# A change to a kernel

A Trainium2 kernel in Tile. Each change is traced through the code before it is run; then its result is given, and at the end why.

## The inputs

From the reference program:

~~~python
D_MODEL = 1024
BATCH = 1
SEQ = 2048
DEPTH = 1
HEAD_DIM = 64
D_MIX = D_MODEL
D_CONV = D_MIX // 2
D_ATTN = D_MIX - D_CONV
N_HEADS = D_ATTN // HEAD_DIM
CONV_WIDTH = 3
DILATED_BRANCHES = ((128, 1), (512, 4), (2048, 16))
BLOCK = 128
D_FF = ((-(-8 * D_MODEL // 3) + 255) // 256) * 256
D_IN = 3 * D_CONV + 3 * D_ATTN
EPS = 1e-6
kernel_name = "hybrid_shortconv_dilated_swa_swiglu"
_drawn_inputs = setup_inputs
def setup_inputs(seed: int = 0) -> dict:
    key = jax.random.key(seed)
    ks = jax.random.split(key, 13)
    f32 = jnp.float32
    def gain(k_, n):
        return 1.0 + 0.05 * jax.random.normal(k_, (DEPTH, n), f32)
    return {
        "x": jax.random.normal(ks[0], (BATCH, SEQ, D_MODEL), f32),
        "g_mix": gain(ks[1], D_MODEL),
        "w_in": jax.random.normal(ks[2], (DEPTH, D_MODEL, D_IN), f32) * D_MODEL ** -0.5,
        "conv_w": jax.random.normal(ks[3], (DEPTH, CONV_WIDTH, D_CONV), f32) * CONV_WIDTH ** -0.5,
        "g_q": gain(ks[4], HEAD_DIM),
        "g_k": gain(ks[5], HEAD_DIM),
        "g_conv_out": gain(ks[6], D_CONV),
        "g_attn_out": gain(ks[7], D_ATTN),
        "w_out": jax.random.normal(ks[8], (DEPTH, D_MIX, D_MODEL), f32) * D_MIX ** -0.5,
        "g_ffn": gain(ks[9], D_MODEL),
        "w_gate": jax.random.normal(ks[10], (DEPTH, D_MODEL, D_FF), f32) * D_MODEL ** -0.5,
        "w_up": jax.random.normal(ks[11], (DEPTH, D_MODEL, D_FF), f32) * D_MODEL ** -0.5,
        "w_down": jax.random.normal(ks[12], (DEPTH, D_FF, D_MODEL), f32) * D_FF ** -0.5,
    }
def setup_inputs(seed=0):
    import zlib
    import numpy as np
    out = dict(_drawn_inputs(seed))
    spreads = {}
    factors = {}
    for name, (base, spread) in spreads.items():
        noise = np.random.default_rng([zlib.crc32(name.encode()), seed]).standard_normal(out[name].shape)
        drawn = base * np.exp(spread * noise) if base else spread * noise
        out[name] = __import__('jax').numpy.asarray(drawn.astype(out[name].dtype))
    for name, factor in factors.items():
        out[name] = (out[name] * factor).astype(out[name].dtype)
    return out
~~~

## The kernel

This version passes the check below. Parts that the changes do not touch are left out, as marked.

~~~python
from contextlib import ExitStack, nullcontext
from itertools import chain, islice
import math
import concourse.bass as bass
import concourse.tile as tile
from concourse import mybir
from concourse.masks import make_identity
F32 = mybir.dt.float32
F16 = mybir.dt.float16
I32 = mybir.dt.int32
AF = mybir.ActivationFunctionType
ALU = mybir.AluOpType
AX = mybir.AxisListType
PSUM = bass.MemoryType.PSUM
DRAM = bass.MemoryType.DRAM
P = 128
S = 2048
D = 1024
KC = D // P
NT = S // P
# ... lines 21 to 23 left out
HD = 64
EPS = 1e-6
class Builder:
# ... lines 27 to 87 left out
    def gains(self, pool, parts, tag, shift):
# ... lines 89 to 91 left out
        for ap in parts:
            n = ap.shape[0] // P
# ... lines 94 to 98 left out
    def weights(self, cols, ux, dst=None, raw=None):
        nc = self.nc
        C = sum(ap.shape[1] for ap in cols)
# ... lines 102 to 104 left out
        for ap in cols:
            n = ap.shape[1]
# ... lines 107 to 116 left out
        sg = self.wsm.tile([P, KC], F32, name="w_sg")
        nc.vector.tensor_scalar_mul(sg, self.g_in[0], s)
        for k in range(KC):
            nc.scalar.activation(wh[:, k], raw[:, k], AF.Copy, scale=sg[:, k:k + 1])
            nc.vector.scalar_tensor_tensor(wl[:, k], raw[:, k], sg[:, k:k + 1], wh[:, k], op0=ALU.mult, op1=ALU.subtract)
# ... lines 122 to 127 left out
    def spill_pair(self, cols, ux, dst, un):
        nc = self.nc
        raws = []
        for ap in cols:
            raw = self.wraw.tile([P, KC, 256], F32, name="wraw")
            nc.sync.dma_start(raw, ap.rearrange("(c p) n -> p c n", p=P))
            raws.append(raw)
        s, u = self.pow2(self.wsm, self.vmax(*(r.rearrange("p k c -> p (k c)") for r in raws)), "w", 13, 13)
        nc.vector.tensor_tensor(un, u, ux, op=ALU.mult)
        sg = self.wsm.tile([P, 4], F32, name="w_sg")
        nc.vector.tensor_scalar(sg, self.g_out[0][:, 4:8], s, 2.0 ** -9, op0=ALU.mult, op1=ALU.mult)
        for i, raw in enumerate(raws):
            wh = self.wsp.tile([P, KC, 256], F16, name="wh")
            wl = self.wsp.tile([P, KC, 256], F16, name="wl")
            for k, f in [(slice(0, 4), s)] + [(4 + k, sg[:, k:k + 1]) for k in range(4)]:
# ... lines 143 to 150 left out
        mm = self.nc.tensor.matmul
        for k in ks:
            self.pe = mm(ps, lhsT=lh(k), rhs=rh(k), start=k == ks[0], stop=False)
            mm(ps, lhsT=lh(k), rhs=rl(k), start=False, stop=False)
            mm(ps, lhsT=ll(k), rhs=rh(k), start=False, stop=k == ks[-1])
            yield
    def transpose(self, out, in_):
        return self.nc.sync.dma_start_transpose(out=out, in_=in_)
    def run(self):
        tc, nc, A = self.tc, self.nc, self.A
        with ExitStack() as ctx:
            cp = ctx.enter_context(tc.tile_pool(name="const", bufs=1))
            self.cp = cp
            dr = self.dr = ctx.enter_context(tc.tile_pool(name="dram", bufs=1, space=DRAM))
            self.d_ya = dr.tile([P, 4, S], F32, name="d_ya")
            self.d_v = [dr.tile([2, S, 2 * HD + 2], F16, name=f"d_v{g}") for g in range(4)]
            self.d_u = [[dr.tile([S, self.W], F32, name=f"d_u{h}_{b}") for b in range(2)] for h in range(H)]
            self.d_wo = [dr.tile([P, 2, KC, 512], F16, name=f"d_wo{g}") for g in range(2)]
            self.d_y = dr.tile([S, 512], F32, name="d_y")
            self.d_x1 = dr.tile([S, D], F32, name="d_x1")
            self.d_h = dr.tile([S // 2, 7, 2 * 512], F16, name="d_h")
            self.d_wd = [dr.tile([P, NF // 2, 2, 512], F16, name=f"d_wd{n}") for n in range(7)]
            self.d_a = dr.tile([P, NF, S], F32, name="d_a")
# ... lines 174 to 180 stand in the diff
            self.wq = ctx.enter_context(tc.tile_pool(name="wq", bufs=2))
            with ExitStack() as c1:
                e = c1.enter_context
                self.psmm = e(tc.tile_pool(name="psmm", bufs=3, space=PSUM))
                self.qk = e(tc.tile_pool(name="qk", bufs=2))
                self.mixer(c1)
                self.fs = ctx.enter_context(tc.tile_pool(name="fs", bufs=1, side="right"))
                self.fw = ctx.enter_context(tc.tile_pool(name="fw", bufs=15, side="right"))
                self.gs = ctx.enter_context(tc.tile_pool(name="gs", bufs=2, side="right"))
                self.psg = ctx.enter_context(tc.tile_pool(name="psg", bufs=4, space=PSUM, side="right"))
                self.out_b()
            self.ffn()
        self.otherwise()
    def setup(self):
        nc, A, cp = self.nc, self.A, self.cp
        self.g_in = self.gains(cp, [A["g_mix"][0]], "gin", 0)
        make_identity(nc, self.ident32)
        nc.vector.memset(self.ones, 1.0)
        for i, b in enumerate(self.SHIFTS):
            nc.vector.memset(self.eps[:, i:i + 1], 4.0 ** -b * EPS)
        nc.scalar.square(self.ones, self.ones)
        self.yamax = cp.tile([P, 16], F32, name="yamax")
        self.ssa = cp.tile([P, NT], F32, name="ssa")
        self.uq = cp.tile([P, 5], F32, name="uq")
        self.uo = self.uoa = cp.tile([P, 2], F32, name="uo")
        self.ga = cp.tile([P, 2, 4], F32, name="ga")
        self.rau = cp.tile([P, 2, NT], F32, name="rau")
        self.wc = cp.tile([P, 4, 3], F32, name="convw")
        for t in range(3):
            nc.scalar.dma_start(self.wc[:, :, t], A["conv_w"][0, t].rearrange("(c p) -> p c", p=P))
    def norm(self, i, xt, hl):
# ... lines 212 to 214 left out
        for j in range(n):
            nc.sync.dma_start(xt[j], self.A["x"][0][(i + j) * P:(i + j + 1) * P])
            nc.scalar.activation(hl[j][:, 0], xt[j], AF.Square, accum_out=ss[:, j:j + 1])
        r = self.rnorm(self.nxs, ss, n, D, f"nx{n}", self.XS)
        for j in range(n):
            h, l = hl[j][:, 0], hl[j][:, 1]
# ... lines 221 to 223 left out
            for q in range(2):
                self.sp = self.transpose(self.x[c][q][:, :, t], hl[j][:, q])
    def conv_steps(self, j, W, before=None, scratch=None):
# ... lines 227 to 234 left out
        for c in range(S // NC):
# ... lines 236 to 250 left out
            w1 = own[:, 0:2] if own is not None else pair(c, "qT").rearrange("p (a b) -> p a b", a=2)
# ... lines 252 to 262 left out
            else:
                nc.scalar.copy(cu[:, 0:2], prev[:, NC:NC + 2])
# ... lines 265 to 301 left out
    def conv_end(self, g):
        nc, cp = self.nc, self.cp
        o = slice(8 * g, 8 * g + 8)
        s, u = self.pow2(cp, self.vmax(self.yamax[:, o]), f"ya{g}", 13 - 9, 13 - 9)
        nc.vector.tensor_scalar_mul(self.ga[:, g], self.g_out[0][:, 0:4], s)
        v = cp.tile([P, 8], F32, name=f"cv_v{g}")
        nc.vector.tensor_scalar(v, self.ssa[:, o], 1.0 / 512, EPS, op0=ALU.mult, op1=ALU.add)
        r = self.rsqrt(cp, v, 8, f"cvr{g}")
        for m in range(2):
            nc.vector.tensor_scalar(self.rau[:, m, o], r, u, self.uoa[:, m:m + 1], op0=ALU.mult, op1=ALU.mult)
    def mixer(self, ctx):
# ... lines 313 to 316 left out
        with tc.tile_pool(name="keep", bufs=1) as self.keep:
            self.in_and_conv()
            self.attention()
    def in_and_conv(self):
        tc, nc, A = self.tc, self.nc, self.A
        w_in, w_out = A["w_in"][0], A["w_out"][0]
        self.d_wq = [self.dr.tile([P, 2, KC, 384], F16, name=f"d_wq{g}") for g in range(5)]
        with ExitStack() as c:
# ... lines 325 to 327 left out
            xp = self.xp = e(tc.tile_pool(name="nx", bufs=6))
# ... lines 329 to 334 left out
            ux = self.cp.tile([P, 1], F32, name="ux")
# ... lines 336 to 344 left out
            def norm(i, n):
                two = self.qk.tile([P, 2, D], F32, name="qT") if i <= 6 < i + n else None
# ... lines 347 to 350 left out
            for m in range(4):
                spills.append(lambda m=m: self.spill([w_in[:, o + m * P:o + (m + 1) * P] for o in (1536, 2048, 2560)], ux,
                                                     self.d_wq[m], self.uq[:, m:m + 1]))
            spills.append(lambda: self.spill(cols(3), ux, self.d_wq[4], self.uq[:, 4:5]))
            for m in range(2):
                spills.append(lambda m=m: self.spill_pair([w_out[:, 256 * q:256 * (q + 1)] for q in (2 * m, 2 * m + 1)],
                                                          self.g_out[1], self.d_wo[m], self.uo[:, m:m + 1]))
            for j in range(3):
# ... lines 359 to 372 left out
                if j == 1:
                    self.g_out = self.gains(self.cp, [A["g_conv_out"][0], A["g_attn_out"][0]], "gout", 9)
                n = -1
                for step in self.conv_steps(j, W, before):
# ... lines 377 to 379 left out
                    if j < 2 and n == (6, 2)[j]:
                        t1 = self.wq.tile([P, 2, KC, 384], F16, name="wq")
                        with tc.issue_after(self.dve.ins), tc.issue_after(self.sp.ins):
                            u1 = self.weights(cols(j + 1), ux, dst=(t1[:, 0], t1[:, 1]))[2]
                    elif n in ((9, 11), (5, 8, 11), (3, 8))[j]:
                        with tc.issue_after(self.sp.ins):
# ... lines 386 to 392 left out
    def attention(self):
        tc = self.tc
        with ExitStack() as c:
# ... lines 396 to 398 left out
            self.up = e(tc.tile_pool(name="up", bufs=1))
            self.at = e(tc.tile_pool(name="at", bufs=1))
            self.pools(e)
            self.attention_pairs()
    def attention_pairs(self):
# ... lines 404 to 427 left out
        sts = [dict() for _ in range(4)]
        for n, _ in enumerate(self.qkv_steps(0, sts[0])):
# ... lines 430 to 432 left out
        for g in range(4):
            a = self.attn_steps(g, sts[g])
            p = self.qkv_steps(g + 1, sts[g + 1]) if g < 3 else tail
# ... lines 436 to 439 left out
            for n, _ in enumerate(a):
                marks.append(self.pe_av.ins)
# ... lines 442 to 447 left out
    def tail_steps(self):
        nc, cp = self.nc, self.cp
# ... lines 450 to 476 left out
    def out_a(self, p):
# ... lines 478 to 484 left out
        xk = self.qk.tile([P, 2, D], F32, name="kb" if p % 2 else "qT")
# ... lines 486 to 492 left out
        for j in range(2):
# ... lines 494 to 506 left out
            self.x1[p].append(x1)
    def out_b(self):
        tc, nc, A = self.tc, self.nc, self.A
        with ExitStack() as c:
            e = c.enter_context
            op = self.op = e(tc.tile_pool(name="op", bufs=1))
            self.g_ffn = self.gains(self.cp, [A["g_ffn"][0]], "gffn", 0)
            self.u_ffn = self.cp.tile([P, 1], F32, name="u_ffn")
# ... lines 515 to 517 left out
            def prep(p):
# ... lines 519 to 521 left out
                for j in range(2):
                    tt = slice((p + 8 * j) * P, (p + 8 * j + 1) * P)
                    nc.sync.dma_start(yb[:, j, 0:512 - HD], self.d_y[tt, 0:512 - HD])
                ss = self.wsm.tile([P, 2, 2], F32, name="op_ss")
                hl = yh[:, p % 2]
# ... lines 527 to 529 left out
                for q, cs in enumerate((slice(0, cut), slice(cut, 512)) if p < 1 else (slice(0, 512),)):
                    for j in range(2):
                        nc.scalar.activation(hl[:, j, 0, cs], yb[:, j, cs], AF.Square, accum_out=ss[:, q, j:j + 1])
# ... lines 533 to 536 left out
                for j in range(2):
                    nc.scalar.activation(hl[:, j, 0], yb[:, j], AF.Copy, scale=r[:, j:j + 1])
                    nc.vector.scalar_tensor_tensor(hl[:, j, 1], yb[:, j], r[:, j:j + 1], hl[:, j, 0], op0=ALU.mult,
                                                   op1=ALU.subtract)
                    self.sp = self.transpose(mt[:, :, :, j].rearrange("p q k t -> p (q k) t"), hl[:, j].rearrange("p q c -> p (q c)"))
                return mt
            def tiles(p, mt):
# ... lines 544 to 547 left out
                for j in range(2):
# ... lines 549 to 558 left out
                    xs.append(xn)
# ... lines 560 to 568 left out
                for src, q, n in ((xs[0].rearrange("p (a b) -> p a b", a=2), 0, 2), (b22.unsqueeze(1), 2, 1),
                                  (t[:, 0:2], 3, 2), (t[:, 2:4], 5, 2)):
                    o = op.tile([P, n, 2, 512], F16, name=f"hl{q}", bufs=2 if n < 2 else 1)
                    nc.scalar.copy(o[:, :, 0], src)
# ... lines 573 to 577 left out
            for p in range(8):
                nx = prep(p + 1) if p < 7 else None
# ... lines 580 to 582 left out
                for n in {5: (0, 5), 6: (4, 1)}.get(p, ()):
                    with tc.issue_after(self.sp.ins):
                        self.ffn_load(self.big, n, 0, self.TAG[n])
                tiles(p, mt)
                mt = nx
                if p in (3, 5):
                    with tc.issue_after(self.dve.ins), tc.issue_after(self.act.ins), tc.issue_after(self.sp.ins):
                        self.Wn.append(self.left(A[("w_gate", "w_up")[len(self.Wn)]][0], 0))
# ... lines 591 to 598 left out
    def wsplit(self, x, s=None):
        w = self.fw.tile([P, 2, 4, P], F16, name="w")
        if s is None:
            self.nc.scalar.copy(w[:, 0], x)
# ... lines 603 to 607 left out
    def left(self, w, f):
# ... lines 609 to 616 left out
        sg = self.wsm.tile([P, KC], F32, name="w_sg")
        nc.vector.tensor_scalar_mul(sg, self.g_ffn[0], s)
        for k in range(KC):
            nc.scalar.activation(raw[:, k], raw[:, k], AF.Copy, scale=sg[:, k:k + 1])
# ... lines 621 to 655 left out
    def ffn(self):
# ... lines 657 to 659 left out
        with ExitStack() as c:
# ... lines 661 to 663 left out
            fp = e(tc.tile_pool(name="fd", bufs=1))
            amax = fp.tile([P, NP, 8], F32, name="amax")
            self.wpow = fp.tile([P, NP], F32, name="wpow")
            with ExitStack() as c2:
# ... lines 668 to 689 left out
                for f in range(NP):
                    W = Wn
                    for cc in range(2):
# ... lines 693 to 705 left out
                        sg = {}
                        def fin(x, ij, src):
                            if x == 0:
                                t = gp.tile([P, 512], F32, name="sg", bufs=4)
                                nc.scalar.activation(t, src, AF.Silu, scale=ug)
                                sg[ij] = t
                            else:
                                a = gp.tile([P, 512], F32, name="a", bufs=3)
                                nc.vector.scalar_tensor_tensor(a, src, uu, sg[ij], op0=ALU.mult, op1=ALU.mult)
# ... lines 715 to 718 left out
                        for x, (Wx, ps) in enumerate(((Wg, pg), (Wu, pu))):
# ... lines 720 to 725 left out
                            s1c = nc.scalar.copy(s1[x], ps[0])
# ... lines 727 to 742 left out
            with ExitStack() as c2:
# ... lines 744 to 746 left out
                sp = fp
# ... lines 748 to 750 left out
                def load_set(b):
                    f0, f1 = sets[b]
                    n_f = f1 - f0
                    m = sp.tile([P, 4], F32, name="am")
                    nc.vector.tensor_reduce(m[:, 0:n_f], amax[:, f0:f1], axis=AX.X, op=ALU.max)
                    nc.vector.tensor_tensor(m[:, 0:n_f], m[:, 0:n_f], self.wpow[:, f0:f1], op=ALU.mult)
                    s, u = self.pow2(sp, self.vmax(m[:, 0:n_f]), f"a{b}", 12, 24)
                    sf = sp.tile([P, 4], F32, name=f"asf{b}")
# ... lines 759 to 764 left out
                def fetch(b, p):
# ... lines 766 to 768 left out
                    for i in range(2):
                        for h in range(2):
                            self.sp = nc.sync.dma_start(raw[:, 0:n_f, 2 * i + h],
                                              self.d_a[:, f0 + NP * h:f1 + NP * h, (p + 8 * i) * P:(p + 8 * i + 1) * P])
                    return raw
                def prep(b, p, sf, raw):
# ... lines 775 to 783 left out
                    L = [None] * 7
                    for n in self.ORDER:
                        L[n] = self.fw.tile([P, 2, 4, P], F16, name="w")
                        nc.scalar.copy(L[n][:, 0, 0:n_f], src[n])
# ... lines 788 to 833 left out
                st = load_set(0)
                L = prep(0, 0, st[0], fetch(0, 0))
                second = fetch(0, 1)
                sp_ = self.sp
                for i in range(NT):
                    t = xp.tile([P, D], F32, name=f"x1_{i}")
                    x1.append(t)
# ... lines 841 to 844 left out
                for n, (b, p) in enumerate(work):
                    nx = []
                    def ahead():
                        if n + 1 < len(work):
                            b1, p1 = work[n + 1]
                            st1 = load_set(b1) if b1 != b else st
                            nx.extend((prep(b1, p1, st1[0], fetch(b1, p1) if n else second), st1))
                    if n:
                        ahead()
                    run(b, p, L, st[2], st[1], None if n else ahead)
                    if nx:
                        L, st = nx
class Fast(Builder):
    XS = 8
    RATE = 1.95
    def check(self):
        nc = self.nc
        nc.vector.tensor_single_scalar(self.dmin, self.dmin, 2.0 ** -6, op=ALU.is_lt)
        nc.vector.tensor_copy(self.low, self.vmax(self.dmin))
    def otherwise(self):
        rv = self.nc.values_load(self.low[0:1].bitcast(I32), min_val=0, max_val=0x3F800000,
                                 skip_runtime_bounds_check_because="it is 0.0 or 1.0")
        with self.tc.If(rv > 0):
            General(self.tc, self.A).run()
    def in_and_conv(self):
# ... lines 870 to 875 stand in the diff
            self.tmp = e(tc.tile_pool(name="tmp", bufs=3))
            self.cvx = e(tc.tile_pool(name="cvx", bufs=4, space=PSUM))
            self.pstr = e(tc.tile_pool(name="pstr", bufs=1, space=PSUM))
            early, norms = ExitStack(), ExitStack()
            self.cs = early.enter_context(tc.tile_pool(name="cs", bufs=2))
            xp = norms.enter_context(tc.tile_pool(name="nx", bufs=6, side="right"))
            self.nxs = norms.enter_context(tc.tile_pool(name="nxs", bufs=3, side="right"))
            self.setup()
            self.uoa = cp.tile([P, 2], F32, name="uoa")
            self.uc = cp.tile([P, 3], F32, name="uc")
            self.sv = cp.tile([P, 4], F32, name="sv")
            ux = self.ux = cp.tile([P, 1], F32, name="ux")
            nc.vector.tensor_scalar_mul(ux, self.g_in[1], 2.0 ** -self.XS)
            raw0 = self.wq.tile([P, 3, KC, P], F32, name="wq")
            t0 = self.wq.tile([P, 2, KC, 384], F16, name="wq")
            W = [None] * 3
            def first(m):
                cs = slice(m * P, (m + 1) * P)
                W[m] = self.weights([w_in[:, 512 * m:512 * m + P]], ux, dst=(t0[:, 0, :, cs], t0[:, 1, :, cs]),
                                    raw=raw0[:, m])
            def norm(i, n):
                two = self.qk.tile([P, 2, D], F32, name="qT") if i <= 6 < i + n else None
                self.norm(i, [two[:, k - 6] if k in (6, 7) else xp.tile([P, D], F32, name="nx_x") for k in range(i, i + n)],
# ... lines 899 to 914 left out
            for step in self.conv_steps(0, W, before):
# ... lines 916 to 918 left out
                if n == 6:
# ... lines 920 to 923 left out
                    with tc.issue_after(self.dve.ins), tc.issue_after(self.sp.ins):
# ... lines 925 to 930 left out
            for g in range(4):
                Wg = Wn
                for i in range(4):
                    with ExitStack() as behind:
# ... lines 935 to 938 left out
                        if (g, i) == (0, 2):
                            self.g_out = self.gains(cp, [A["g_conv_out"][0], A["g_attn_out"][0]], "gout", 9)
# ... lines 941 to 945 left out
    def operands(self, g):
# ... lines 947 to 956 left out
        sg = self.wsm.tile([P, KC], F32, name="w_sg")
        nc.vector.tensor_scalar_mul(sg, self.g_in[0], s)
        for k in range(KC):
            nc.scalar.activation(raw[:, k], raw[:, k], AF.Copy, scale=sg[:, k:k + 1])
# ... lines 961 to 963 left out
        def split(n, src):
            W[n] = self.ring.tile([P, 2, 4, 192], F16, name="w")
            hi, lo = (W[n][:, q].rearrange("p k (a d) -> p k a d", a=3) for q in range(2))
            nc.scalar.copy(hi, src)
# ... lines 968 to 971 left out
    def qk_constants(self):
        nc, A, kp = self.nc, self.A, self.keep
# ... lines 974 to 993 left out
    def project(self, g, c, W):
# ... lines 995 to 1033 left out
                      nc.vector.scalar_tensor_tensor(vl, fv, sv, vh, op0=ALU.mult, op1=ALU.subtract).ins]
        rows = slice(512 * c, 512 * (c + 1))
        for h in range(2):
            nc.sync.dma_start(self.d_v[g][h, rows].rearrange("(t p) c -> p t c", p=P),
                              vs[:, h].rearrange("p t x d -> p t (x d)"))
        ss, r, t = (fq.tile([P, 16], F32, name=nm) for nm in ("qk_ss", "qkr_y", "qkr_t"))
        nc.vector.tensor_reduce(ss, nv.rearrange("p x b d -> p (x b) d"), axis=AX.X, op=ALU.add)
        nc.scalar.activation(t, ss, AF.Ln, scale=1.0 / HD, bias=self.lnb[:, 0:1])
        nc.scalar.activation(r, t, AF.Exp, scale=-0.5, bias=self.lnb[:, 1:2])
        nc.vector.tensor_scalar(ss, ss, 1.0 / HD, EPS, op0=ALU.mult, op1=ALU.add)
        nc.vector.scalar_tensor_tensor(t, r, -0.5 * 2.0 ** -22, r, op0=ALU.mult, op1=ALU.mult)
        nc.vector.tensor_tensor(t, t, ss, op=ALU.mult)
        nc.vector.scalar_tensor_tensor(r, t, 1.5, r, op0=ALU.add, op1=ALU.mult)
        p = nc.gpsimd
        p.tensor_tensor(nv, fi[:, :, 0:128].rearrange("p x (b d) -> p x b d", b=2),
                        r.rearrange("p (x b) -> p x b", b=2).unsqueeze(3).broadcast_to([P, 8, 2, HD]), op=ALU.mult)
        nk = nv[:, :, 1]
        hl = self.qkhl
        self.marks.append(p.tensor_tensor(nk, nk, self.kgain.unsqueeze(1).broadcast_to([P, 8, HD]), op=ALU.mult).ins)
        for h in range(2):
            q, k = n[:, h, :, 0], n[:, h, :, 1]
            nc.scalar.copy(hl[:, :, h, 0], q)
            nc.scalar.copy(hl[:, :, 2 + h], k.unsqueeze(2).broadcast_to([P, 4, 2, HD]))
            p.tensor_tensor(hl[:, :, h, 1], q, hl[:, :, h, 0], op=ALU.subtract)
# ... lines 1058 to 1063 stand in the diff
        for m in range(3):
            o = 512 * m + (j + 1) * P
            nc.sync.dma_start(raw[:, :, m * P:(m + 1) * P], w_in[:, o:o + P].rearrange("(c p) n -> p c n", p=P))
        s, u = self.pow2(self.wsm, self.vmax(raw.rearrange("p k c -> p (k c)")), "w", 13, 13)
        nc.vector.tensor_tensor(self.uc[:, j:j + 1], u, self.ux, op=ALU.mult)
        sg = self.wsm.tile([P, KC], F32, name="w_sg")
        nc.vector.tensor_scalar_mul(sg, self.g_in[0], s)
        for k in range(KC):
            nc.scalar.activation(raw[:, k], raw[:, k], AF.Copy, scale=sg[:, k:k + 1])
        for m in range(3):
            w = self.tmp.tile([P, 2, KC, P], F16, name="t4")
            src = raw[:, :, m * P:(m + 1) * P]
            nc.scalar.copy(w[:, 0], src)
            nc.gpsimd.tensor_tensor(w[:, 1], src, w[:, 0], op=ALU.subtract)
            nc.sync.dma_start(self.d_wc[j][:, m], w)
    def spill_out(self, half, m):
        nc, w_out = self.nc, self.A["w_out"][0]
        raws = []
        for q in range(2):
            raw = self.tmp.tile([P, 4, 256], F32, name="t4")
            nc.sync.dma_start(raw, w_out[512 * half:512 * (half + 1), 512 * m + 256 * q:512 * m + 256 * (q + 1)]
                              .rearrange("(c p) n -> p c n", p=P))
            raws.append(raw)
        s, u = self.pow2(self.wsm, self.vmax(*(r.rearrange("p k c -> p (k c)") for r in raws)), "w", 13, 13)
        nc.vector.tensor_tensor((self.uoa, self.uo)[half][:, m:m + 1], u, self.g_out[1], op=ALU.mult)
        if half:
            sg = self.wsm.tile([P, 4], F32, name="w_sg")
            nc.vector.tensor_scalar(sg, self.g_out[0][:, 4:8], s, 2.0 ** -9, op0=ALU.mult, op1=ALU.mult)
            parts = [(k, sg[:, k:k + 1]) for k in range(4)]
        else:
            parts = [(slice(0, 4), s)]
        for q, raw in enumerate(raws):
# ... lines 1096 to 1098 left out
            nc.scalar.copy(w[:, 0], raw)
# ... lines 1100 to 1102 left out
    def conv_steps(self, j, W, before=None):
        nc, wc = self.nc, self.wc
        prev = late = None
        for c in range(4):
# ... lines 1107 to 1131 left out
            else:
                nc.scalar.copy(cu[:, 0:2], prev[:, 512:514])
            prev = cu
            nc.vector.scalar_tensor_tensor(cu[:, 2:514], ups, u, y, op0=ALU.mult, op1=ALU.mult)
            nc.scalar.activation(y, cu[:, 2:514], AF.Copy, scale=wc[:, j, 2:3])
            nc.vector.scalar_tensor_tensor(y, cu[:, 1:513], wc[:, j, 1:2], y, op0=ALU.mult, op1=ALU.add)
            nc.vector.scalar_tensor_tensor(y, cu[:, 0:512], wc[:, j, 0:1], y, op0=ALU.mult, op1=ALU.add)
            yield True
            gb, u = yield from gemm(1)
            self.dve = nc.vector.scalar_tensor_tensor(y, gb, u, y, op0=ALU.mult, op1=ALU.mult)
            nc.sync.dma_start(self.d_ya[:, j, t], y)
            at = c % 2 * 8 + 2 * j + c // 2
            nc.vector.tensor_reduce(self.yamax[:, at:at + 1], y, axis=AX.X, op=ALU.max,
                                    apply_absolute_value=True)
            s2 = self.sq[c] if j == 1 else self.cs.tile([P, 512], F32, name="c2", bufs=2)
            nc.scalar.activation(s2, y, AF.Square)
            if j > 1:
                nc.gpsimd.tensor_tensor(self.sq[c], self.sq[c], s2, op=ALU.add)
                s2 = self.sq[c]
            yield True
            late = s2 if j in (0, 3) else None
        self.last = late
    def load_pair(self, g, st):
        nc = self.nc
        for i, (nm, x) in enumerate((("qT", "qT"), ("ka", "ka"), ("kb", "kl"))):
            st[x] = self.qk.tile([P, 2, S], F16, name=nm, bufs=2)
# ... lines 1158 to 1169 stand in the diff
        t = self.vp.tile([P, NT, 2 * HD + 2], F16, name="v", bufs=2)
        if b == 1:
            for n in (0, 2):
                nc.sync.dma_start(t.rearrange("p (n r) c -> p n (r c)", n=4)[:, n:n + 2],
                                  dv.rearrange("(n p r) c -> p n (r c)", n=4, r=4)[:, n:n + 2])
        elif b == 2:
            nc.sync.dma_start(t.rearrange("p r c -> p (r c)"), dv.rearrange("(p r) c -> p (r c)", r=16))
        else:
            nc.sync.dma_start(t, dv.rearrange("(n p) c -> p n c", p=P))
        return t
    def attn_steps(self, g, st, nx):
        nc = self.nc
        uv = self.at.tile([P, 1], F32, name="uv")
        nc.vector.tensor_scalar_mul(uv, self.uq[:, g:g + 1], 2.0 ** 17)
# ... lines 1184 to 1196 stand in the diff
                ts = slice(c, c + n)
                bm = self.at.tile([P, NT], F32, name="bm", bufs=2)[:, 0:n]
                X = [r[:, ts] for r in (U[h, 0], R[h, 1], R[h, 2])]
# ... lines 1200 to 1206 stand in the diff
                nc.vector.tensor_scalar_mul(bm, bm, uv)
                y = self.y7[:, ts] if last else X[0][:, :, 0:HD]
# ... lines 1209 to 1215 stand in the diff
                    return q[:, u * P:(u + n) * P]
                if b == 1:
                    return q16.rearrange("p (x j) (n a) -> p j n x a", j=4, n=4)[:, u % 4, u // 4:u // 4 + n]
                return q16[:, u]
            def keys(u):
                o, d = ((u * P, 1), (u // 4 * 512 + u % 4, 4), (u, 16))[b]
                return [k[:, o:o + (P - 1) * d + 1:d] for k in (ka, kl)]
            step = 4 if b == 1 else 1
            if b == 1:
                tiles = [[4 * n + j for j in (j0, j0 + 1) for n in (n0, n0 + 1)] for n0 in (0, 2) for j0 in (0, 2)]
            else:
                tiles = [list(range(u0, u0 + 4)) for u0 in ((0, 8, 4, 12) if last and b == 0 else range(0, NT, 4))]
            for us in tiles:
                av = self.psav.tile([P, 4, HD + 1], F32, name="av")
                for pr in ((us,) if b == 2 else (us[0:2], us[2:4])):
                    if b == 2:
                        runs = [(u, u, 1) for u in pr]
                    else:
                        u, w = pr
                        runs = [(u, u, 2), (w, w, 1)]
                        if u >= step:
                            runs.insert(0, (u - step, u, 1))
                    at, o = {}, 0
                    sp = self.pss.tile([P, 512], F32, name="s")
                    for kb_, u, n in runs:
                        for i, k in enumerate(keys(kb_)):
                            nc.tensor.matmul(sp[:, o:o + n * P], lhsT=k, rhs=queries(u, n), start=i == 0, stop=i == 1)
# ... lines 1243 to 1255 stand in the diff
                    for u in pr:
                        ops = [(et[:, x, at[kb_, u]], Vb[:, kb_, c:c + HD + 1]) for x, c in ((0, 0), (0, HD + 1), (1, 0))
                               for kb_ in (u - step, u) if (kb_, u) in at]
                        for n_, (p_, v_) in enumerate(ops):
                            self.pe_av = nc.tensor.matmul(av[:, us.index(u)], lhsT=p_, rhs=v_, start=n_ == 0,
# ... lines 1261 to 1270 stand in the diff
                du = self.d_u[2 * g + h][b - 1]
                if b == 1:
                    for x in range(4):
                        nc.sync.dma_start(du.rearrange("(n a x r) c -> x a n (r c)", n=4, x=4, r=4)[x],
                                          Ub.rearrange("p (n r) c -> p n (r c)", n=4)[32 * x:32 * x + 32])
                else:
                    nc.sync.dma_start(du.rearrange("(p r) c -> p (r c)", r=16), Ub.rearrange("p r c -> p (r c)"))
# ... lines 1278 to 1284 stand in the diff
        self.psav = e(tc.tile_pool(name="psav", bufs=2, space=PSUM))
    def few(self):
# ... lines 1287 to 1303 stand in the diff
        nc.vector.tensor_scalar(self.bound, m, -HD ** 0.5, 15 * math.log(2.0), op0=ALU.mult, op1=ALU.add)
    def attention(self):
        with self.tc.tile_pool(name="q16", bufs=1) as self.q16:
            super().attention()
    def attention_pairs(self):
        nc, at = self.nc, self.at
        self.cs = at
        self.sq = [self.row[:, 0:512], self.row[:, 512:1024]] + [at.tile([P, 512], F32, name=f"sq{c}") for c in (2, 3)]
# ... lines 1312 to 1318 stand in the diff
                pass
        marks, done, lag = [], 0, 12
        n = 0
        for g in range(4):
            for _ in self.attn_steps(g, sts[g], sts[g + 1]):
                marks.append(self.pe_av.ins)
                with self.tc.issue_after(marks[n - lag]) if n >= lag else nullcontext():
                    while done < self.RATE * (n + 1):
                        next(fill, None)
                        done += 1
                n += 1
        for _ in fill:
            pass
    def fill(self):
        nc = self.nc
        def load(j):
            t = self.wq.tile([P, 3, 2, KC, P], F16, name="wq")
            nc.sync.dma_start(t, self.d_wc[j])
            return t
        t = load(0)
        for j in range(3):
            nx = load(j + 1) if j < 2 else None
            yield from self.conv_steps(j + 1, [(t[:, m, 0], t[:, m, 1], self.uc[:, j:j + 1])
                                               for m in range(3)])
            t = nx
        yield from self.tail_out()
class General(Builder):
    W = HD + 2
    RATES = (4.52, 3.49, 3.2, 2.1)
    def qkv_steps(self, g, st):
# ... lines 1349 to 1353 left out
        st["u"] = u
        yield
        qT = self.qk.tile([P, 2, 4, 4, P], F16, name="qT")
        ka, kl = (self.qk.tile([P, 4, 2, 512], F16, name=nm, bufs=2) for nm in ("ka", "kb"))
        dv = self.d_v[g]
        for i in range(0, NT, 4):
# ... lines 1360 to 1393 left out
            hl = self.qkhl
            for h in range(2):
                q, k = n4[:, :, h], n4[:, :, 2 + h]
                nc.scalar.copy(hl[:, h, :, 0], q)
                nc.scalar.copy(hl[:, 2 + h], k.unsqueeze(2).broadcast_to([P, 4, 2, HD]))
                nc.gpsimd.tensor_tensor(hl[:, h, :, 1], q, hl[:, h, :, 0], op=ALU.subtract)
                nc.gpsimd.tensor_tensor(hl[:, 4 + h, :, 0], k, hl[:, 2 + h, :, 0], op=ALU.subtract)
            for n_, dst in enumerate((qT.rearrange("p h j n t -> p (h j) n t")[:, :, i // 4],
                                      ka[:, i // 4].rearrange("p h (j t) -> p (h j) t", j=4),
                                      kl[:, i // 4].rearrange("p h (j t) -> p (h j) t", j=4))):
                self.transpose(dst, hl[:, 2 * n_:2 * n_ + 2].rearrange("p h j x d -> p (h j x d)"))
            yield
        st.update(qT=qT, ka=ka, kl=kl)
    def load_v(self, g, h, b):
        nc = self.nc
        dv = self.d_v[g][h]
        t = self.vp.tile([P, NT, 2 * HD + 2], F16, name="v", bufs=2)
# ... lines 1411 to 1415 left out
        else:
            for r in range(4):
                nc.sync.dma_start(t[32 * r:32 * r + 32], dv.rearrange("(n p r) c -> r p n c", n=NT, r=4)[r])
        return t
    def attn_steps(self, g, st):
        nc = self.nc
        uv = self.at.tile([P, 1], F32, name="uv")
        nc.vector.tensor_scalar_mul(uv, st["u"], 2.0 ** 20)
        V, U, R = {}, {}, {}
        for h, b in [(h, b) for h in range(2) for b in (1, 2, 0)]:
            qT = st["qT"][:, h]
            ka, kl = (st[x][:, :, h] for x in ("ka", "kl"))
            if b == 1:
                qn = self.at.tile([P, S], F16, name="qn", bufs=1)
                for n in range(4):
                    nc.gpsimd.tensor_copy(qn[:, n * 512:(n + 1) * 512].rearrange("p (t j) -> p t j", j=4),
                                          qT[:, :, n].rearrange("p j t -> p t j"))
            V[h, b] = self.load_v(g, h, b)
            last = g == 3 and h == 1
            def combine(c, n):
                ts = slice(c, c + n)
                bm = self.at.tile([P, NT], F32, name="bm", bufs=2)[:, 0:n]
                w = self.at.tile([P, 3, NT], F32, name="cw", bufs=2)[:, :, 0:n]
                X = [r[:, ts] for r in (U[h, 0], R[h, 1], R[h, 2])]
                nc.vector.tensor_tensor(bm, X[0][:, :, HD + 1], X[1][:, :, HD + 1], op=ALU.min)
                nc.vector.tensor_tensor(bm, bm, X[2][:, :, HD + 1], op=ALU.min)
                for q in range(3):
                    nc.vector.tensor_tensor(w[:, q], bm, X[q][:, :, HD + 1], op=ALU.subtract)
                nc.scalar.activation(w, w, AF.Exp)
                X = [x[:, :, 0:HD + 1] for x in X]
                e = nc.vector if last else nc.gpsimd
                for q in range(3):
                    e.tensor_tensor(X[q], X[q], w[:, q].unsqueeze(2).broadcast_to([P, n, HD + 1]), op=ALU.mult)
                e.tensor_tensor(X[1], X[1], X[2], op=ALU.add)
                e.tensor_tensor(X[0], X[0], X[1], op=ALU.add)
                nc.vector.reciprocal(bm, X[0][:, :, HD])
                nc.vector.tensor_scalar_mul(bm, bm, uv)
                y = self.y7[:, ts] if last else X[0][:, :, 0:HD]
                e.tensor_tensor(y, X[0][:, :, 0:HD], bm.unsqueeze(2).broadcast_to([P, n, HD]), op=ALU.mult)
                if not last:
                    i = (2 * g + h) * HD
                    nc.sync.dma_start(self.d_y.rearrange("(t p) c -> p t c", p=P)[:, :, i:i + HD], y)
            Ub = U[h, b] = self.up.tile([P, NT, HD + 2], F32, name="u", bufs=3)
            Vb = V[h, b]
            def query(u):
                if b == 0:
                    return qn[:, u * P:(u + 1) * P]
                if b == 1:
                    return qT[:, u % 4, u // 4]
                return qT[:, u % 4].rearrange("p n t -> p (n t)")[:, u // 4::4]
# ... lines 1466 to 1477 left out
            mask = self.masks[b == 0]
            def has_prev(u):
                return 1 if (b == 0 and u > 0) or (b == 1 and u >= 4) else 0
            for u0 in (0, 8, 4, 12) if last and b == 0 else range(0, NT, 4):
                av = self.psav.tile([P, 4, HD + 1], F32, name="av")
                four = not has_prev(u0 + 3)
                for us in (range(u0, u0 + 4),) if four else (range(u0, u0 + 2), range(u0 + 2, u0 + 4)):
                    blocks = [(u, x) for u in us for x in range(1 - has_prev(u), 2)]
                    nb = len(blocks)
                    at = {u: slice(P * blocks.index((u, 1 - has_prev(u))), P * blocks.index((u, 1)) + P) for u in us}
                    sp = self.pss.tile([P, 512], F32, name="s")
                    for u in us:
# ... lines 1490 to 1492 left out
                        for x in range(len(hi)):
                            o = sp[:, at[u].start + x * w:at[u].start + (x + 1) * w]
                            nc.tensor.matmul(o, lhsT=query(u), rhs=hi[x], start=True, stop=False)
                            nc.tensor.matmul(o, lhsT=query(u), rhs=lo[x], start=False, stop=True)
                    sm = self.ep.tile([P, 512], F32, name="sm", bufs=2) if four else sp
                    for u in us:
                        nc.vector.tensor_tensor_reduce(sm[:, at[u]], sp[:, at[u]], mask[:, P - P * has_prev(u):256],
                                                       accum_out=Ub[:, u, HD + 1:HD + 2], op0=ALU.add,
                                                       op1=ALU.min, scale=self.nkap, scalar=3e38)
                    et = self.ep.tile([P, 8, P], F16, name="et", bufs=4)[:, 0:2 * nb]
                    for u in us:
                        nc.scalar.activation(sm[:, at[u]], sm[:, at[u]], AF.Exp, scale=-1.0, bias=Ub[:, u, HD + 1:HD + 2])
                    w = nb * P
                    if four:
# ... lines 1507 to 1509 left out
                        nc.scalar.copy(et[:, 0:nb], pt)
                        nc.vector.tensor_tensor(et[:, nb:2 * nb], pt, et[:, 0:nb], op=ALU.subtract)
                    else:
                        eh = self.ep.tile([P, 8 * P], F16, name="eh", bufs=4)[:, 0:2 * w]
                        nc.scalar.copy(eh[:, 0:w], sm[:, 0:w])
                        nc.vector.tensor_tensor(eh[:, w:2 * w], sm[:, 0:w], eh[:, 0:w], op=ALU.subtract)
                        self.transpose(et, eh)
                    for u in us:
# ... lines 1518 to 1520 left out
                        for n_, (p_, v_) in enumerate(ops):
                            self.pe_av = nc.tensor.matmul(av[:, u - u0], lhsT=p_, rhs=v_, start=n_ == 0,
                                                          stop=n_ == len(ops) - 1)
                    yield
                nc.scalar.copy(Ub[:, u0:u0 + 4, 0:HD + 1], av)
                if last and b == 0:
                    combine(u0, 4)
            if b > 0:
                du = self.d_u[2 * g + h][b - 1]
                if b == 1:
                    nc.sync.dma_start(du.rearrange("(n p r) c -> p n (r c)", n=4, r=4),
                                      Ub.rearrange("p (n r) c -> p n (r c)", n=4))
                else:
                    nc.sync.dma_start(du.rearrange("(p r) c -> p (r c)", r=16), Ub.rearrange("p r c -> p (r c)"))
                t = R[h, b] = self.up.tile([P, NT, HD + 2], F32, name=f"r{b}")
                nc.sync.dma_start(t, du.rearrange("(b p) c -> p b c", p=P))
            elif not last:
                combine(0, NT)
    def pools(self, e):
        tc = self.tc
        self.pss = e(tc.tile_pool(name="pss", bufs=3, space=PSUM))
        self.pst = e(tc.tile_pool(name="pst", bufs=1, space=PSUM))
        self.psav = e(tc.tile_pool(name="psav", bufs=1, space=PSUM))
    def few(self):
        return self.pst.tile([P, 4, P], F32, name="pt")[:, 0, 0:4]
    def constants(self, m, u):
        nc = self.nc
        self.masks = []
        for name, pattern in (("mask", [[1, P]]), ("mask4", [[1, 4], [4, 32]])):
            mask = self.at.tile([P, 256], F32, name=name)
            nc.gpsimd.memset(mask, 0.0)
            for x, sg in ((0, 1), (1, -1)):
                m = mask[:, x * P:(x + 1) * P]
                if len(pattern) > 1:
                    m = m.rearrange("p (j t) -> p j t", j=4)
                nc.gpsimd.affine_select(m, m, pattern=[[sg * a, n] for a, n in pattern], compare_op=ALU.is_ge,
                                        fill=-1e30, base=0, channel_multiplier=-sg)
            self.masks.append(mask)
# ... lines 1559 to 1566 left out
def kernel(**inputs):
# ... lines 1568 to 1574 left out
    for name in _INS:
        a = _np.ascontiguousarray(inputs[name])
        arrays[f"in_{name}_dram"] = a
        args[name] = nc.dram_tensor(f"in_{name}_dram", a.shape, _mybir.dt.from_np(a.dtype), kind="ExternalInput").ap()
    out = nc.dram_tensor("out_0_dram", (1, S, D), F32, kind="ExternalOutput").ap()
# ... lines 1580 to 1584 left out
~~~

## The check

Each version is built for the chip and then run in the instruction-level simulator with its race detector on. The run must end, and the outputs must be finite and agree with the reference within bounds. A version can fail by a data race, a semaphore race, a deadlock, NaN or inf, wrong values, a read of memory that it has not written, or a refusal by the build. The simulator fills memory that was never written with NaN and refuses most reads of bytes that still belong to an earlier tile. Tile gives a tile its slot at its first write; tiles of one tag take their slots in the order in which the code first writes them, while other ready work may be reordered; a deadlock over slots is found when the kernel is built.

## Change 1, to the kernel above

~~~diff
--- before.py
+++ after.py
@@ -174,7 +174,7 @@
             self.ident32 = cp.tile([P, P], F32, name="ident32")
             self.ones = cp.tile([P, 1], F32, name="ones")
             self.eps = cp.tile([P, 3], F32, name="eps")
-            self.dmin = cp.tile([P, 11], F32, name="dmin")
+            self.dmin = cp.tile([P, 32], F32, name="dmin")
             self.low = cp.tile([P, 1], F32, name="low")
             self.wsm = ctx.enter_context(tc.tile_pool(name="wsm", bufs=3))
             self.big = ctx.enter_context(tc.tile_pool(name="big", bufs=1))
@@ -870,6 +870,7 @@
         tc, nc, A = self.tc, self.nc, self.A
         w_in, cp, dr = A["w_in"][0], self.cp, self.dr
         self.d_wc = [dr.tile([P, 3, 2, KC, P], F16, name=f"d_wc{j}") for j in range(3)]
+        self.d_q16 = [dr.tile([S, 2 * P], F16, name=f"d_q16{g}") for g in range(4)]
         self.d_qk = [dr.tile([S, 6 * P], F16, name=f"d_qk{g}") for g in range(4)]
         with ExitStack() as c:
             e = c.enter_context
@@ -1058,6 +1059,9 @@
             p.tensor_tensor(hl[:, :, 4 + h, 0], k, hl[:, :, 2 + h, 0], op=ALU.subtract)
         nc.sync.dma_start(self.d_qk[g][rows].rearrange("(j p) c -> p j c", p=P),
                           hl.rearrange("p j i x d -> p j (i x d)"))
+        for a in range(8):
+            nc.sync.dma_start(self.d_q16[g].rearrange("(r c j a) e -> c a r j e", r=NT, c=4, j=4)[c, a],
+                              hl[16 * a:16 * a + 16, :, 0:2].rearrange("p j i x d -> p j (i x d)"))
     def spill_conv(self, j):
         nc, w_in = self.nc, self.A["w_in"][0]
         raw = self.wq.tile([P, KC, 384], F32, name="wq")
@@ -1158,12 +1162,9 @@
             for c in range(4):
                 o = slice(512 * c, 512 * (c + 1))
                 self.transpose(st[x][:, :, o], self.d_qk[g][o, 256 * i:256 * (i + 1)])
-        st.setdefault("q16", [None, None])
-    def regroup(self, st, h):
-        t = st["q16"][h] = self.q16.tile([P, NT, P], F16, name="q16", bufs=2)
-        for n in range(4):
-            self.nc.gpsimd.tensor_copy(t[:, :, 32 * n:32 * n + 32],
-                                       st["qT"][:, h, 512 * n:512 * (n + 1)].rearrange("p (a r) -> p r a", r=NT))
+        st["q16"] = self.q16.tile([P, 2, NT, P], F16, name="q16", bufs=2)
+        for r in range(0, NT, 4):
+            self.transpose(st["q16"][:, :, r:r + 4].rearrange("p h r a -> p h (r a)"), self.d_q16[g][P * r:P * (r + 4)])
     def load_v(self, g, h, b):
         nc = self.nc
         dv = self.d_v[g][h]
@@ -1184,13 +1185,9 @@
         U, R = {}, {}
         for h, b in [(h, b) for h in range(2) for b in (1, 2, 0)]:
             q, ka, kl = (st[x][:, h] for x in ("qT", "ka", "kl"))
-            q16 = st["q16"][h]
-            if (h, b) == (0, 2):
-                self.regroup(st, 1)
+            q16 = st["q16"][:, h]
             if (h, b) == (1, 1) and g < 3:
                 self.load_pair(g + 1, nx)
-            if (h, b) == (1, 0) and g < 3:
-                self.regroup(nx, 0)
             Vb = self.load_v(g, h, b)
             last = g == 3 and h == 1
             def combine(c, n):
@@ -1200,7 +1197,7 @@
                 e = nc.vector if last else nc.gpsimd
                 e.tensor_tensor(X[1], X[1], X[2], op=ALU.add)
                 e.tensor_tensor(X[0], X[0], X[1], op=ALU.add)
-                d = 2 * g + h + c // 4
+                d = 2 * (2 * g + h) + c // n
                 nc.vector.tensor_reduce(self.dmin[:, d:d + 1], X[0][:, :, HD], axis=AX.X, op=ALU.min)
                 nc.vector.tensor_scalar_max(bm, X[0][:, :, HD], 2.0 ** -7)
                 nc.vector.reciprocal(bm, bm)
@@ -1209,7 +1206,7 @@
                 e.tensor_tensor(y, X[0][:, :, 0:HD], bm.unsqueeze(2).broadcast_to([P, n, HD]), op=ALU.mult)
                 if not last:
                     i = (2 * g + h) * HD
-                    nc.sync.dma_start(self.d_y.rearrange("(t p) c -> p t c", p=P)[:, :, i:i + HD], y)
+                    nc.sync.dma_start(self.d_y.rearrange("(t p) c -> p t c", p=P)[:, ts, i:i + HD], y)
             Ub = U[h, b] = self.up.tile([P, NT, HD + 1], F32, name="u", bufs=3)
             def queries(u, n):
                 if b == 0:
@@ -1243,13 +1240,17 @@
                         for x in range(n):
                             at[kb_, u + x * step] = slice(o + x * P, o + (x + 1) * P)
                         o += n * P
-                    if b < 2:
-                        nc.vector.tensor_tensor(sp[:, 0:o], sp[:, 0:o], self.masks[b][:, 512 - o:512], op=ALU.add)
                     e = self.ep.tile([P, 512], F32, name="sm", bufs=3)[:, 0:o]
                     nc.scalar.activation(e, sp[:, 0:o], AF.Exp, scale=self.kap, bias=self.bound)
-                    if b == 2:
-                        nc.gpsimd.affine_select(e, e, pattern=[[0, 4], [1, P]], compare_op=ALU.is_ge, fill=0.0, base=0,
-                                                channel_multiplier=-1)
+                    bl = e.rearrange("p (n c) -> p n c", c=P)
+                    d0 = o // P % 2
+                    for m, sg in ((bl, 1),) if b == 2 else ((bl[:, 1 - d0::2], 1), (bl[:, d0::2], -1)):
+                        pattern = [[0, m.shape[1]], [sg, P]]
+                        if b == 1:
+                            m = m.rearrange("p n (j t) -> p n j t", j=4)
+                            pattern[1:] = [[sg, 4], [4 * sg, 32]]
+                        nc.gpsimd.affine_select(m, m, pattern=pattern, compare_op=ALU.is_ge, fill=0.0, base=0,
+                                                channel_multiplier=-sg)
                     et = self.ep.tile([P, 2, 512], F16, name="et", bufs=4)[:, :, 0:o]
                     nc.scalar.copy(et[:, 0], e)
                     nc.vector.tensor_tensor(et[:, 1], e, et[:, 0], op=ALU.subtract)
@@ -1261,10 +1262,10 @@
                                                           stop=n_ == len(ops) - 1)
                     yield
                 if b == 1:
-                    nc.scalar.copy(Ub.rearrange("p (n r) c -> p r n c", n=4)[:, us[0] % 4:us[0] % 4 + 2, us[0] // 4:us[0] // 4 + 2],
-                                   av.rearrange("p (r n) c -> p r n c", r=2))
+                    nc.vector.tensor_copy(Ub.rearrange("p (n r) c -> p r n c", n=4)[:, us[0] % 4:us[0] % 4 + 2, us[0] // 4:us[0] // 4 + 2],
+                                          av.rearrange("p (r n) c -> p r n c", r=2))
                 else:
-                    nc.scalar.copy(Ub[:, us[0]:us[0] + 4], av)
+                    nc.vector.tensor_copy(Ub[:, us[0]:us[0] + 4], av)
                 if last and b == 0:
                     combine(us[0], 4)
             if b > 0:
@@ -1278,7 +1279,8 @@
                 t = R[h, b] = self.up.tile([P, NT, HD + 1], F32, name=f"r{b}")
                 nc.sync.dma_start(t, du.rearrange("(b p) c -> p b c", p=P))
             elif not last:
-                combine(0, NT)
+                combine(0, 8)
+                combine(8, 8)
     def pools(self, e):
         tc = self.tc
         self.pss = e(tc.tile_pool(name="pss", bufs=3, space=PSUM))
@@ -1287,17 +1289,6 @@
         return self.pss.tile([P, 512], F32, name="s")[:, 0:4]
     def constants(self, m, u):
         nc = self.nc
-        self.masks = []
-        for b in range(2):
-            mask = self.keep.tile([P, 512], F32, name=f"mask{b}")
-            nc.gpsimd.memset(mask, 0.0)
-            for x in range(4):
-                sg = 1 if x % 2 else -1
-                t = mask[:, x * P:(x + 1) * P].rearrange("p (x a) -> p x a", x=4)
-                pattern = [[32 * sg, 4], [sg, 32]] if b == 0 else [[sg, 4], [4 * sg, 32]]
-                nc.gpsimd.affine_select(t, t, pattern=pattern, compare_op=ALU.is_ge, fill=-1e30, base=0,
-                                        channel_multiplier=-sg)
-            self.masks.append(mask)
         self.kap = self.keep.tile([P, 1], F32, name="kap")
         nc.vector.tensor_scalar_mul(self.kap, u, HD ** -0.5 * 2.0 ** -22)
         self.bound = self.keep.tile([P, 1], F32, name="bound")
@@ -1312,7 +1303,6 @@
         self.y7 = self.row.rearrange("p (t d) -> p t d", d=HD)
         sts = [dict() for _ in range(5)]
         self.load_pair(0, sts[0])
-        self.regroup(sts[0], 0)
         fill = self.fill()
         with self.tc.issue_after(self.pe.ins):
             for _ in islice(fill, 24):
~~~

### Trace

1. The hunks, in order.
   - `dmin` grows from [P, 11] to [P, 32] F32 in the const pool.
   - New DRAM tiles `d_q16[g]`, [2048, 256] F16.
   - `project` adds eight sync DMAs per chunk, from `hl` to `d_q16`.
   - `load_pair` drops `regroup`. It allocates `q16` as [P, 2, 16, P] F16 with bufs=2 and fills it by four DMA transposes.
   - `attn_steps` takes `q16` by head and drops two `regroup` calls.
   - `combine` uses a new `dmin` column index.
   - The `d_y` store takes `ts`.
   - The PSUM mask add is replaced by `affine_select` on SBUF `e` after the exp.
   - The `av` evacuation moves from ScalarE to VectorE.
   - `combine(0, NT)` becomes two halves.
   - `self.masks` and the first `regroup` are removed.

2. Rows of `d_q16`. In `"(r c j a) e -> c a r j e"` with r=16, c=4, j=4, a is 2048/256 = 8, and the row is 128r + 32c + 8j + a. The source partition is 16a + r in tile j of chunk c, which is token 512c + 128j + 16a + r. Its quotient by 16 is 32c + 8j + a and its remainder is r.
   - First trip (c=0, a=0): tokens 128j + r go to rows 128r + 8j.
   - Middle (c=2, a=3, j=1, r=5): token 1024+128+48+5 = 1205 = 16·75+5, and the row is 640+64+8+3 = 715 = 640+75.
   - Last (c=3, a=7, j=3, r=15): token 2047, row 1920+96+24+7 = 2047.

   The eight values of a cover all 128 partitions. Both sides are [16, 4, 256], with the last dimension contiguous. The partition step is dim 0 of the SBUF side only, which is the form that the Trainium skill (DMA: Bandwidth & Descriptors) requires. Every row is written once.

3. Contents of `q16`. Are q high and low already in `hl` when the DMAs read it? `nc.scalar.copy(hl[:, :, h, 0], q)` and `p.tensor_tensor(hl[:, :, h, 1], q, ...)` for both heads precede the DMA in the code, and Tile orders the read after them. The columns are i·128 + x·64 + d for i in 0, 1, the same 256 columns from which `qT` is loaded out of `d_qk`.
   - Each transpose reads [512, 256] and writes [P, 2, 512], the same shapes as the one just above it.
   - `q16[:, h, r, a]` becomes row 128r + a, which is token 16a + r. The old regroup wrote token 512n + 16a' + r at 32n + a', so the two agree.
   - All transposes are issued from `nc.sync`, so there is one transposing stream and the two-stream corruption does not arise.

4. Lifetime of `q16`. `load_pair(0)` takes slot 0. For g=0, `load_pair(1)` at (1, 1) takes slot 1. For g=1, `load_pair(2)` needs slot 0, whose last readers are the queries of g=0, written earlier in the code. The last load is at g=2. `qT` follows the same schedule, and no reader of an old slot comes after the write that needs it. The removed `regroup` leaves no printed caller.

5. Space. `q16` goes from 2·4096 to 2·8192 bytes, +8192. The masks give back 2·2048 = 4096, and `dmin` adds 84 before padding. The net is about 4 KiB per partition. Many of the pools open at that time are in left-out lines, so no total can be formed.

6. Mask blocks for b=0 and b=1. With `u >= step`, `runs` gives [previous u, diagonal u, previous w, diagonal w], o=512 and d0=0. `bl[:, 1::2]` takes sign 1 (blocks 1, 3) and `bl[:, 0::2]` takes sign -1 (blocks 0, 2). Without a predecessor, o=384, d0=1, the diagonals are `bl[:, 0::2]` (0, 2) and the previous block is `bl[:, 1::2]` (1). The old code used `masks[b][:, 512 - o:512]` with sign 1 on odd blocks of four, which is the same assignment in both cases.

7. Mask patterns. Sign 1 with multiplier -1 keeps query t >= key p. Sign -1 with multiplier 1 keeps p >= t. For b=0, `[[sg, P]]` equals the old 32x + a. For b=1 the columns are ordered x, a with in-block position x + 4a, and `[[0, n], [sg, 4], [4*sg, 32]]` gives just that. For b=2, `[[0, 4], [1, P]]` is unchanged. Could an unmasked exp overflow? `bound` is built from a maximum and adds 15·ln 2 for the largest score. Branch 2 already exponentiates before its select with the same bias, so masked positions stay finite until filled with 0.0. `e` is an SBUF tile of `ep`, so GpSimd touches no PSUM. The following `scalar.copy` and subtract read the filled `e`, and Tile orders them after it.

8. Evacuation. `nc.vector.tensor_copy` reads `av` as one F32 PSUM input and writes SBUF `Ub`. Both APs are [P, 2, 2, 65] for b=1, and [P, 4, 65] otherwise. VectorE may read PSUM, and Tile guards the bank against the matmuls.

9. Halves of `combine`. Calls (0, 8) and (8, 8) read tokens tiles 0..7 and 8..15 of `U` and `R`. `d_y[:, ts, i:i + HD]` has 8 tiles, matching `y`. Each half stores its own rows, and together they cover all 16.

10. Columns of `dmin`, `d = 2 * (2 * g + h) + c // n`.
    - g=0, h=0: c=0 gives 0, c=8 gives 1.
    - g=1, h=1: 6 and 7.
    - g=3, h=0: 12 and 13.
    - g=3, h=1: `combine(us[0], 4)` with us[0] = 0, 8, 4, 12 gives 14, 16, 15, 17.

    So columns 0..17 are written, 18 of them, with no collision. The old index gave 0..6 and 7..10, all 11 columns of the old tile.

11. Who writes columns 18..31 of the [P, 32] tile? The printed `setup` clears `ones` and `eps` but not `dmin`. The allocation in `run` is bare, and no hunk adds a memset. The 11 old columns needed no clearing, since `combine` wrote every one. No printed line writes the other 14.

12. Who reads them? `nc.vector.tensor_single_scalar(self.dmin, self.dmin, 2.0 ** -6, op=ALU.is_lt)` takes the whole tile, all 32 columns, and `self.vmax(self.dmin)` takes it again. The const pool has bufs=1 and stays open through `self.ffn()` in `run`, so those 56 bytes per partition belong to `dmin` alone and hold the simulator's NaN fill. Could the compare hide it? If a NaN compares as not less, the result is 0.0, and `low` and the output stay finite. Even so, the instruction reads bytes that were never written, which the check names as a failure. The Trainium skill does not say what the compare gives for NaN.

13. Weighing. The row map, transposes, masks and halves all close. The unwritten columns 18..31 are read on every schedule, because `check` takes the full tile. The first failure forecast is a read of never-written memory. NaN on the way is the alternative name for the same event. A pass would need a left-out initialisation of `dmin` or a simulator that lets the compare absorb the NaN. The unsummed space growth ranks below.

Verdict before the run: it reads memory that it has not written, or goes out of bounds (chance of passing: 17 in 100).

### Result

The version read memory that it had not written, or went out of bounds.

~~~text
RuntimeError: Attempt to read data for sbuf tensor dmin_97 (id: 9) accessed memory that's partially uninitialized
~~~

## Trying a fix

Steps 11 and 12 found this fault: `dmin_97` is the `dmin` tile, partially uninitialized because columns 18 to 31 of its 32 are never written, yet `check` reads the whole tile. A width equal to step 10's 18 written columns leaves nothing unwritten for either reader.

~~~diff
--- before.py
+++ after.py
@@ -175,5 +175,5 @@
             self.ones = cp.tile([P, 1], F32, name="ones")
             self.eps = cp.tile([P, 3], F32, name="eps")
-            self.dmin = cp.tile([P, 32], F32, name="dmin")
+            self.dmin = cp.tile([P, 18], F32, name="dmin")
             self.low = cp.tile([P, 1], F32, name="low")
             self.wsm = ctx.enter_context(tc.tile_pool(name="wsm", bufs=3))
~~~

The seven non-last heads write columns 0 to 13 and the last head writes 14 to 17, so all 18 columns hold minima when `check` reads them. The tile shrinks, so space is no new risk. An even width of 18 should suit `vmax`, which took 11 before. What remains is a fault that the stop at `dmin` hid, such as wrong values from `q16` or the masks, but those steps closed on paper. Chance of passing: 88 in 100.

The patched version passed the check.

The run confirms that 18 columns are enough for `check` and that no later fault stood behind it in the simulator; the patched version was not run on a chip. The patch cures the fault: each column that `check` reads has a writer. It adds no order and gives up only the spare columns of the wider tile. The suitability of 18 for `vmax`, whose body is left out, was a guess that the run bore out.

## Why change 1 failed

Bytes of a tile that a VectorE instruction such as this compare reads have to be written before they are read; the rule comes from the stated check. Before the change the same whole-tile read stood in `check`, protected because `combine` wrote all 11 columns of the old tile.

On a chip (not run) the 14 columns would hold leftover bytes. Any of them below 2^-6, zero included, likely sets `low` and makes `with self.tc.If(rv > 0):` run `General` needlessly. The reduction is a maximum by name, its body left out, so leftovers should not hide a real low value. Lost time is the expected harm; whether the output could suffer is not settled.

The trace in hindsight. The forecast was right, and steps 10 to 12 decided it. Step 11's sentence that no printed line writes the other 14 columns is too broad: the in-place compare in `check` has the whole tile as its output, but it reads those columns first, so the fault stands. Step 5 formed no total because pools are left out; its net of 8192 - 4096 + 84 = 4180 bytes before padding holds, and the patched version, whose `dmin` is 56 bytes narrower, fits. Step 7's finite exponentials rest partly on how the maximum is formed, in left-out lines. The pass of the patched version settles, for the simulator, the doubts over the row map, masks, halves and slots. Step 12's question of how NaN compares stays open, because the read was refused.

To carry over. When a change resizes a tile or re-indexes what is written to it, list every column written before each read, over all loop trips, and compare that set with the columns that the read takes.
